# A change to a kernel

A Trainium2 kernel in raw Bass. Each change is traced through the code before it is run; then its result is given, and at the end why.

## The inputs

From the reference program:

~~~python
D_MODEL = 1024
BATCH = 1
SEQ = 256
DEPTH = 2
N_MEM = 256
D_FF = 2816
EPS = 1e-6
GLA_HEADS = 4
GLA_DK = D_MODEL // 2 // GLA_HEADS
GLA_DV = D_MODEL // GLA_HEADS
GLA_GATE_RANK = 16
GLA_GATE_TAU = 16.0
GLA_CHUNK = 64
MLA_HEADS = 8
MLA_Q_RANK = 384
MLA_KV_RANK = 256
MLA_NOPE = 128
MLA_ROPE = 64
MLA_DV = 128
ROPE_BASE = 10000.0
Q_BLOCK = 128
MEM_HEADS = 4
MEM_DH = 128
MEM_Q_WIDTH = MEM_HEADS * MEM_DH
MIX_WIDTH = D_MODEL + MEM_Q_WIDTH
GLA_WIDTHS = (GLA_HEADS * GLA_DK, GLA_HEADS * GLA_DK, GLA_HEADS * GLA_DV,
              GLA_GATE_RANK, GLA_HEADS * GLA_DV, MEM_Q_WIDTH)
GLA_IN = sum(GLA_WIDTHS)
GLA_SPLITS = tuple(int(c) for c in np.cumsum(GLA_WIDTHS)[:-1])
MLA_WIDTHS = (MLA_Q_RANK, MLA_KV_RANK, MLA_ROPE, MEM_Q_WIDTH)
MLA_IN = sum(MLA_WIDTHS)
MLA_SPLITS = tuple(int(c) for c in np.cumsum(MLA_WIDTHS)[:-1])
N_GLA = (DEPTH + 1) // 2
N_MLA = DEPTH // 2
RET_HEADS = 4
RET_QK_DIM = 128
RET_V_DIM = 256
MLSTM_HEADS = 4
MLSTM_QK_DIM = 128
def setup_inputs(seed=0):
    out = dict(first_inputs(seed))
    for name, value in second_inputs(seed + 1).items():
        if name != "x":
            out[name + "_2"] = value
    return out
def setup_inputs(seed=0):
    import zlib
    import numpy as np
    out = dict(_drawn_inputs(seed))
    spreads = {}
    factors = {'ffn1_norm': 3.849,
     'ffn2_norm': 5.106,
     'mix_norm': 2.693,
     'mem_norm': 8.0,
     'memq_norm': 8.0,
     'memk_norm': 8.0,
     'gla_b_alpha': 2.801,
     'gla_out_norm': 5.767,
     'mla_q_norm': 8.0,
     'mla_kv_norm': 8.0,
     'mla_qn_norm': 8.0,
     'mla_qr_norm': 8.0,
     'mla_kn_norm': 8.0,
     'mla_kr_norm': 8.0,
     'b_merge_2': 8.0,
     'conv_b_2': 8.0,
     'ret_norm_g_2': 26.29,
     'mlstm_norm_g_2': 190.991}
    for name, (base, spread) in spreads.items():
        noise = np.random.default_rng([zlib.crc32(name.encode()), seed]).standard_normal(out[name].shape)
        drawn = base * np.exp(spread * noise) if base else spread * noise
        out[name] = __import__('jax').numpy.asarray(drawn.astype(out[name].dtype))
    for name, factor in factors.items():
        out[name] = (out[name] * factor).astype(out[name].dtype)
    return out
~~~

## The kernel

This version passes the check below. Parts that the changes do not touch are left out, as marked.

~~~python
from contextlib import ExitStack
import numpy as np
import concourse.bass as bass
from concourse import mybir
F32 = mybir.dt.float32
F32R = mybir.dt.float32r
BF16 = mybir.dt.bfloat16
U32 = mybir.dt.uint32
ACT = mybir.ActivationFunctionType
ALU = mybir.AluOpType
AX_X = mybir.AxisListType.X
P = 128
T = 256
D = 1024
DT = D // P
# ... lines 16 to 20 left out
PIECES = 4
PEEL = 2
HEADS = 4
# ... lines 24 to 38 left out
PAIRS2 = IN2_SLOTS - 1
# ... lines 40 to 53 left out
PARAMS = {}
# ... lines 55 to 65 left out
for _group in ((("ones", 128), ("ident", 128)),
# ... lines 67 to 73 left out
    if "ones" in dict(_group):
        NCOMMON = _at
NCONST = max(o + w for o, w in CONSTS.values())
SECOND = ("ret_decay", "ml_mask", "cos_r", "sin_r")
def steps(*names):
    at = {name: i + 1 for i, name in enumerate(names)}
    return lambda name, n=0: n * len(names) + at[name]
def build(nc, d_slots, d_x, d_mem, d_params, d_params2, d_consts, d_lngb, d_out):
    with ExitStack() as ctx:
        def sb(name, shape, dt=F32):
            return ctx.enter_context(nc.sbuf_tensor(name, shape, dt))
        def sem(name):
            return ctx.enter_context(nc.semaphore(name))
        raw = sb("raw", [P, RING, SLOT])
        whi = sb("whi", [P, RING, SLOT], F32R)
        wlo = sb("wlo", [P, RING, SLOT], F32R)
        x = sb("x", [P, DT, T])
        sb("pad_in", [P, 8])
        in_hi = sb("in_hi", [P, 12, T], F32R)
        in_lo = sb("in_lo", [P, 12, T], F32R)
        sb("pad_params", [P, 8])
        params = sb("params", [P, NPARAM])
        params2 = sb("params2", [P, LAYERS * NPARAM2])
        consts = sb("consts", [P, NCONST])
# ... lines 98 to 103 stand in the diff
        eps = sb("eps", [P, 2])
        ps = ctx.enter_context(nc.psum_tensor("ps", [P, 8, 512], F32))
        def const(name):
            o, w = CONSTS[name]
            return consts[:, o:o + w]
        def par(name, i=0):
            o, _ = PARAMS[name]
# ... lines 111 to 114 left out
        def view(o, *shape):
            n = int(np.prod(shape))
            v = ws[:, o:o + n]
            if len(shape) == 2:
                v = v.rearrange("p (a b) -> p a b", b=shape[1])
            elif len(shape) == 3:
                v = v.rearrange("p (a b c) -> p a b c", b=shape[1], c=shape[2])
            return v
        def banks(b, n, *shape):
            v = ps[:, b:b + n, :].rearrange("p a b -> p (a b)")
            m = int(np.prod(shape))
# ... lines 126 to 135 left out
        ones, ones_half, ident = const("ones"), const("ones_half"), const("ident")
# ... lines 137 to 140 left out
        hi_ready, lo_ready, slot_used = sem("hi_ready"), sem("lo_ready"), sem("slot_used")
        consts_set = sem("consts_set")
        evicted = sem("evicted")
# ... lines 144 to 147 left out
        piece_full = [[sem(f"piece{c}_{i}") for i in range(PIECES - 1)] + [raw_full[c]] for c in range(3)]
# ... lines 149 to 166 left out
        ret_act, ret_dve, ret_pe = sem("ret_act"), sem("ret_dve"), sem("ret_pe")
        ml_act, ml_dve, ml_pe = sem("ml_act"), sem("ml_dve"), sem("ml_pe")
        hn_stats, hn_var, hn_log, hn_r = sem("hn_stats"), sem("hn_var"), sem("hn_log"), sem("hn_r")
        hn_shift, hn_done, hn_turned = sem("hn_shift"), sem("hn_done"), sem("hn_turned")
        mix_dve, acc_bank = sem("mix_dve"), sem("acc_bank")
# ... lines 172 to 177 stand in the diff
            sem("ln_sum"), sem("ln_stats"), sem("ln_mean"), sem("ln_rstd"), sem("ln_centred"))
        y_done, y_turned, tok_hi, tok_lo = sem("y_done"), sem("y_turned"), sem("tok_hi"), sem("tok_lo")
        h_turned, ln_log = sem("h_turned"), sem("ln_log")
# ... lines 181 to 187 left out
        def act_hi(act, c, r=0):
# ... lines 189 to 192 left out
            act.activation(whi[:, j], raw[:, j], ACT.Copy).then_inc(hi_ready, 1)
        def dve_lo(dve, c, r=0):
            j = c % RING
            dve.wait_ge(hi_ready, c + 1 + 3 * r)
            dve.tensor_tensor(wlo[:, j], raw[:, j], whi[:, j].bitcast(F32), ALU.subtract).then_inc(lo_ready, 1)
        def dve_narrow_lo(dve, c, n, at, r=0):
# ... lines 199 to 201 left out
            dve.tensor_tensor(hi[:, :, at:at + n], full[:, :, 0:n], hi[:, :, 0:n].bitcast(F32), ALU.subtract).then_inc(lo_ready, 1)
# ... lines 203 to 207 left out
        def act_piece_hi(act, c, i):
            act.wait_ge(piece_full[c][i], 16)
            w = slice(i * PIECE, (i + 1) * PIECE)
            act.activation(whi[:, c, w], raw[:, c, w], ACT.Copy).then_inc(hi_ready if i == PIECES - 1 else piece_hi, 1)
# ... lines 212 to 219 left out
        def pe_piece(pe, c, k):
            i, part = divmod(k, DT // PIECES)
# ... lines 222 to 230 left out
        def pe_weight(pe, out, j, o, hi, lo, start, stop, n=P):
# ... lines 232 to 270 left out
        def pe_wide(pe, outs, j, g, free=None, at=range(DT)):
            for t in range(2):
                if g == 0 and free is not None:
                    pe.wait_ge(evicted, free + t)
# ... lines 275 to 284 left out
        def pe_acc_slot(pe, j, hi, lo, first=False):
# ... lines 286 to 290 left out
        def act_split(act, src, hi):
            act.activation(hi, src, ACT.Copy).then_inc(split_hi, 1)
        def dve_split(dve, n, src, hi, lo):
            dve.wait_ge(split_hi, n + 1)
            dve.tensor_tensor(lo, src, hi.bitcast(F32), ALU.subtract).then_inc(split_lo, 1)
# ... lines 296 to 298 left out
        def act_rms_factor(act, n, sums, factor, dim, exact=False):
            act.wait_ge(rms_pe, n + 1)
            act.activation(factor, sums, ACT.Ln, scale=1.0 / dim, bias=eps[:, 0:1]).then_inc(rms_act, 1)
# ... lines 302 to 315 left out
        SQUARE_STEPS = 7
        def pool_squares(pool, n, ready, src, sq, step, done):
            first = n * (SQUARE_STEPS - 1)
            for i in range(4):
# ... lines 320 to 323 left out
                if i:
                    pool.wait_ge(step, first + 2 * i)
                    pool.tensor_tensor(sq[:, 0:2], sq[:, 0:2], v, ALU.add).then_inc(done if i == 3 else step, 1)
# ... lines 327 to 339 left out
        def ffn_banks(f):
            up0, sums = (3, 6) if is_first(f) else (6, 3)
            return banks(up0, 1, 512), banks(sums, 1, T)
        def pair(v):
            return v.rearrange("p (a b) -> p a b", a=2)
        def pe_ffn(pe, f, c, r3, parts=None, between=None):
# ... lines 346 to 355 left out
            def down(i, s, i3, hi, lo, first=False):
                pe.wait_ge(lo_ready, c + s + 1 + 3 * r3 + 3 * i3)
                pe.wait_ge(ffn_hl, fb + i + 1)
                pe_acc_slot(pe, (c + s) % RING, lambda kk: hi[:, kk], lambda kk: lo[:, kk], first).then_inc(slot_used, 1)
# ... lines 360 to 400 left out
        def act_first_hi(act, c, u):
            j = c % RING
            act.wait_ge(raw_full[j], 16 * (c // RING + 1))
            act.activation(first_hi(u), raw[:, j], ACT.Copy).then_inc(hi_ready, 1)
        def dve_first_lo(dve, c, u):
            j = c % RING
            dve.wait_ge(hi_ready, c + 1)
            dve.tensor_tensor(first_lo(u), raw[:, j], first_hi(u).bitcast(F32), ALU.subtract).then_inc(lo_ready, 1)
# ... lines 409 to 416 left out
        def act_tok_hi(act, m, t):
            for h in range(2):
                act.wait_ge(y_turned, 4 * m + 2 * t + h + 1)
                src = turn_bank(m, t, h).rearrange("p (a b) -> p a b", a=4)
                act.activation(in_hi[:, 4 * h:4 * h + 4, t * P:(t + 1) * P], src, ACT.Copy).then_inc(tok_hi, 1)
        def dve_tok_lo(dve, m, t):
            for h in range(2):
# ... lines 424 to 426 left out
                dve.tensor_tensor(in_lo[:, k, a], src, in_hi[:, k, a].bitcast(F32), ALU.subtract).then_inc(tok_lo, 1)
# ... lines 428 to 462 left out
        def pe_down_part(pe, j, hi, lo, t, h, first=False):
# ... lines 464 to 542 left out
        def act_ffn_in_tile(act, gain, k):
            act.activation(in_hi[:, k], x[:, k], ACT.Copy, scale=par(gain, k)).then_inc(fin_hi, 1)
# ... lines 545 to 565 left out
        def act_ffn(act, f, c, r3, normed, after_first=None, then=None):
# ... lines 567 to 576 left out
            def hidden_hi(i, used, hi):
                act.wait_ge(ffn_mul, fb + i + 1)
                if used is not None:
                    act.wait_ge(slot_used, used + c + 3 * r3)
                act.activation(flat(hi), hidden, ACT.Copy).then_inc(ffn_hh, 1)
# ... lines 582 to 601 left out
            else:
                act.wait_ge(h_turned, f - 3)
                act.activation(flat(h_hi), ps[:, 3, :], ACT.Copy).then_inc(ffn_hh, 1)
# ... lines 605 to 629 left out
        def dve_ffn(dve, f, c, r3, normed, before_last=None, then=None):
            fb = f * FPAIRS
            def gate(i, gate_slots, src):
                if normed:
                    dve.wait_ge(slot_used, gate_slots + c + 3 * r3)
                    dve.wait_ge(ffn_silu, fb + i)
                    dve.tensor_tensor(pair(gate_n), pair(src), bcast(stat[:, :], 2), ALU.mult).then_inc(ffn_gate, 1)
                    dve.wait_ge(ffn_silu, fb + i + 1)
                    dve.tensor_tensor(pair(silu_t), pair(silu_t), bcast(stat[:, :], 2), ALU.mult).then_inc(ffn_scaled, 1)
            def mul(i, up_slots, src=up_ps):
# ... lines 640 to 647 left out
                else:
                    dve.tensor_tensor(pair(hidden), pair(silu_t), src, ALU.mult).then_inc(ffn_mul, 1)
            def hidden_lo(i, hi, lo):
                dve.wait_ge(ffn_hh, fb + i + 1)
                src = ps[:, 3, :] if isinstance(i, int) and i == 0 and not normed else hidden
                dve.tensor_tensor(flat(lo), src, flat(hi).bitcast(F32), ALU.subtract).then_inc(ffn_hl, 1)
# ... lines 654 to 697 left out
        AP_, AD, AA = steps("scores", "turned", "out"), steps("max", "neg", "recip", "probs0", "probs1"), steps("exp", "copied")
# ... lines 699 to 737 left out
        def dve_att_max(dve, n, b, probs):
            row_max, neg_max, _, _ = att_rows(n)
# ... lines 740 to 750 left out
        def act_att_exp(act, n, b, probs):
            _, neg_max, row_sum, _ = att_rows(n)
# ... lines 753 to 760 left out
        def dve_att_scale(dve, n, probs):
            _, _, row_sum, row_rec = att_rows(n)
# ... lines 763 to 796 left out
        def pe_head_norm(pe, n, sq, sums=head_sums, mat=None, squares=None):
# ... lines 798 to 873 left out
        def act_mem(act, c, n, e):
            def evict(s):
                if s % 2 == 0:
                    act.wait_ge(wide_half, W_MEM[n] + s // 2 + 1)
                else:
                    act.wait_ge(slot_used, c + s + 1)
                src = ps[:, 4 + (e + s) % 3, :]
                if s < 2:
                    act.activation(flat(mem_k)[:, 512 * s:512 * s + 512], src, ACT.Copy).then_inc(evicted, 1)
                else:
                    act.activation(mem_v[:, s - 2], src, ACT.Copy).then_inc(evicted, 1)
# ... lines 885 to 936 left out
        E_MEM, E_IN, E_B2 = (0, 18), (4, 22), 27
        W_MEM, W_GLA, W_B2, W_LAYER2 = (0, 6), 2, 8, 8
        assert E_IN[0] + 14 == E_MEM[1] and E_IN[1] + MLA_IN_SLOTS == E_B2
        GA = steps("low", "abs", "exp", "log", "en", "e", "e_last", "e_b", "decay")
# ... lines 941 to 1062 left out
        def act_gla(act):
            c = L0_IN
            def used(s):
                act.wait_ge(slot_used, c + s + 1)
            def copy(s, out, func=ACT.Copy):
                act_hi(act, c + s + 2)
                used(s)
                src = ps[:, 4 + (E_IN[0] + s - 1) % 3, :]
                act.activation(out, src if len(out.shape) == 2 else pair(src), func).then_inc(evicted, 1)
# ... lines 1072 to 1101 left out
            act.wait_ge(evicted, E_IN[0] + S_V - 1)
# ... lines 1103 to 1148 left out
        def dve_gla(dve):
            def lo(s):
                dve_lo(dve, L0_IN + s + 2)
# ... lines 1152 to 1162 left out
            dve.scalar_tensor_tensor(g_z, g_z, 0.0, g_t0, ALU.min, ALU.subtract).then_inc(gla_dve, 1)
            dve.wait_ge(gla_dve, GD("min"))
            dve.tensor_tensor_scan(g_b, const("chunk_scan"), g_z, 0.0, ALU.mult, ALU.add).then_inc(gla_dve, 1)
            dve.wait_ge(gla_dve, GD("scan"))
            dve.tensor_tensor(chunks(g_t0), chunks(g_b), last_of(g_b, GLA_C // 2 - 1), ALU.subtract).then_inc(gla_dve, 1)
# ... lines 1168 to 1170 left out
            dve.wait_ge(evicted, E_IN[0] + S_QM - 1)
# ... lines 1172 to 1174 left out
            dve.tensor_tensor(chunks(g_t0), last_of(g_b, GLA_C - 1), chunks(g_b), ALU.subtract).then_inc(gla_dve, 1)
# ... lines 1176 to 1182 left out
            dve.wait_ge(gla_act, GA("decay"))
# ... lines 1184 to 1202 left out
            dve.wait_ge(gla_pe, GP("scores"))
# ... lines 1204 to 1230 left out
            def gated(t, pair_):
                dve.wait_ge(evicted, E_IN[0] + S_R + 2 * pair_ + t)
# ... lines 1233 to 1245 left out
            gated(1, 0).then_inc(gla_dve, 1)
            gated(0, 1)
            lo(14)
            gated(1, 1).then_inc(gla_dve, 1)
# ... lines 1250 to 1303 left out
        def pe_mla(pe):
            c = L1_IN
            def run(a, b):
                for s in range(a, b):
                    pe.wait_ge(lo_ready, c + s + 1)
                    pe.wait_ge(evicted, E_IN[1] + s - 2)
                    pe_pair(pe, ps[:, 4 + (E_IN[1] + s) % 3, :], (c + s) % RING, MIX_AT).then_inc(slot_used, 1)
            pe.wait_ge(lo_ready, c + 1)
            pe.wait_ge(evicted, E_IN[1] - 2)
# ... lines 1313 to 1317 left out
            def latent_sums(out, group):
                k0, n, _, dim = group
# ... lines 1320 to 1324 left out
            def chunk(i):
# ... lines 1326 to 1328 left out
                if i >= 2:
                    pe.wait_ge(mla_dve, MD(f"copy{i - 2}"))
                j = (c + u) % RING
                if i in TOK:
                    places = KV_AT if i < 2 else CQ_AT
                    for t in range(2):
                        o, a = out[:, t * 512:(t + 1) * 512], slice(t * P, (t + 1) * P)
                        for k, at in enumerate(places):
                            first = k * 1024 + 512 * i if i < 2 else k * 512
# ... lines 1338 to 1356 left out
            def sums(i):
                pe_head_norm(pe, RMS_CHUNK, m_sq[i % 2], chunk_sums(i), ones_half, (mla_sq, i + 1))
            def turn_chunk(i):
                pe.wait_ge(mla_dve, MD(f"copy{i}"))
# ... lines 1361 to 1365 left out
            def scores(n):
# ... lines 1367 to 1402 left out
            pe.matmul(kv_sums, const("rope_swap"), m_kr, start=True, stop=True).then_inc(mla_turn, 1)
            pe.wait_ge(split_lo, SPLIT_LAT + 1)
            chunk(0)
            pe.wait_ge(evicted, E_B2)
# ... lines 1407 to 1452 left out
        def act_mla(act):
            c = L1_IN
            def copy(s):
                act.wait_ge(slot_used, c + s + 1)
                act.activation(flat(m_in[:, 2 * s:2 * s + 2]), ps[:, 4 + (E_IN[1] + s) % 3, :], ACT.Copy).then_inc(evicted, 1)
# ... lines 1458 to 1464 left out
            def keep(i):
                act.wait_ge(tok_turned, TOK.index(i) + 1)
                act.activation(CHUNKS[i][0], chunk_sums(i), ACT.Copy, scale=par(CHUNKS[i][1])).then_inc(tok_kept, 1)
            def value(t):
                wait_chunk(act, 5 + t)
                act.activation(m_v[:, t], chunk_ps(5 + t), ACT.Copy).then_inc(mla_act, 1)
            def square(i):
# ... lines 1472 to 1474 left out
                else:
                    act.wait_ge(mla_dve, MD(f"copy{i}"))
# ... lines 1477 to 1480 left out
            def turned(n):
# ... lines 1482 to 1498 left out
            act.wait_ge(evicted, E_IN[1] + 2)
# ... lines 1500 to 1506 left out
            act.wait_ge(evicted, E_IN[1] + 4)
# ... lines 1508 to 1515 left out
            act.wait_ge(evicted, E_B2)
# ... lines 1517 to 1555 left out
        def dve_mla(dve):
            c = L1_IN
            c = L1_UP
            def copy(i):
                wait_chunk(dve, i)
                dve.tensor_copy(CHUNKS[i][0], chunk_ps(i)).then_inc(mla_dve, 1)
# ... lines 1562 to 1604 left out
            dve.tensor_tensor(m_kr_t, kv_sums, const("sin_m"), ALU.mult).then_inc(mla_dve, 1)
            dve.tensor_tensor(m_kr, m_kr, const("cos_m"), ALU.mult).then_inc(mla_dve, 1)
# ... lines 1607 to 1629 left out
            dve.tensor_tensor(m_qr_t, banks(0, 2, 4, T), bcast(const("sin_m"), 4), ALU.mult).then_inc(mla_dve, 1)
            scale_tok(4)
            dve.tensor_tensor(m_qr, m_qr, bcast(const("cos_m"), 4), ALU.mult).then_inc(mla_dve, 1)
# ... lines 1633 to 1643 left out
                if n < 6:
                    scale(n + 1)
                dve_lo(dve, L1_OUT + n)
# ... lines 1647 to 1653 stand in the diff
        ROW_I, ROW_F, ROW_B, ROW_M, ROW_E = range(5)
        ROW_A = ROW_I
# ... lines 1656 to 1679 stand in the diff
        hn_v, hn_scale, hn_bias, l_rd = (sb(f"hn_{name}", [P, 8]) for name in ("v", "scale", "bias", "rd"))
        def dve_head_stats(dve, n, rd=None):
            for t in range(2):
                for h in range(HEADS):
                    last = dve.bn_stats(hn_parts[:, 4 * t + h], head_out(t, h))
# ... lines 1685 to 1690 left out
            if rd is None:
# ... lines 1692 to 1745 left out
        def dve_ln_add(dve, l, i, v, new, t, part):
            dve.scalar_tensor_tensor(v, v, DEEP_ALPHA, new, ALU.mult, ALU.add).then_inc(ln_sum, 1)
            dve.wait_ge(ln_sum, LN_SUMS * l + i)
            dve.bn_stats(ln_parts6[:, t, 6 * part:6 * part + 6], v).then_inc(ln_stats, 1)
# ... lines 1750 to 1755 left out
        def dve_ln_tok(dve, l, which, t, stats, parts):
# ... lines 1757 to 1762 left out
            for h in range(2):
                v = x_tok[:, t, h]
                dve.scalar_tensor_tensor(v, v, ln_mv[:, t, 0:1], g[:, h], ALU.subtract, ALU.mult).then_inc(ln_centred, 1)
            dve.wait_ge(ln_rstd, q + 1)
            for h in range(2):
# ... lines 1768 to 1785 stand in the diff
        def pair2(s):
            return s - (s > S_GATES)
        def bank2(s):
            return ps[:, 4 + (E_B2 + pair2(s)) % 3, :]
# ... lines 1790 to 1797 left out
        def layer2_pe(pe, l):
            r3 = l * (LAYER2_SLOTS // RING)
            er = l * PAIRS2
            sp = SPLIT_B2 + l * SPLITS2
            def run(a, b):
                for s in range(a, b):
                    pe.wait_ge(lo_ready, B2 + s + 1 + 3 * r3)
                    pe.wait_ge(evicted, E_B2 + pair2(s) - 2 + er)
                    pe_pair(pe, bank2(s), (B2 + s) % RING).then_inc(slot_used, 1)
            def wide(a, g):
                pe.wait_ge(lo_ready, B2 + a + g + 1 + 3 * r3)
                pe_wide(pe, (bank2(a), bank2(a + 1)), (B2 + a + g) % RING, g, E_B2 + pair2(a) - 2 + er)
            n = 2 * l
            pe.wait_ge(evicted, E_B2 + er - 1)
            pe_first_pair(pe, (bank2(S_RV0), bank2(S_RV0 + 1)), 2 * l, B2 + 3 * r3, True)
            run(S_RQK, S_GATES)
            pe.wait_ge(lo_ready, B2 + S_GATES + 1 + 3 * r3)
            for k in range(DT):
                last = pe_narrow(pe, (B2 + S_GATES) % RING, k, k)
            last.then_inc(slot_used, 1)
# ... lines 1818 to 1828 stand in the diff
                    o = 256 + 8 * i + 4 * t
                    last = pe.matmul(ps[:, 7, o:o + 4], rows[0:4, row, t * P:(t + 1) * P], ident[0:4, 0:4],
                                     start=True, stop=True, skip_group_check=True)
            last.then_inc(ml_pe, 1)
            run(S_MQK + 1, S_MV)
            for s in (S_MV, S_MV + 2):
                wide(s, 0)
                wide(s, 1)
            pe.wait_ge(hn_done, n + 1)
            wide(S_RG, 0)
# ... lines 1839 to 1849 stand in the diff
            run(S_GA, S_GB + 2)
            pe.wait_ge(ret_dve, TD("gated", l))
# ... lines 1852 to 1870 left out
            for i in proj(B2_RET, 0, RET_AT, parts({0: 1, 4: 2, 6: 3})):
                if i == 0:
                    pe.wait_ge(evicted, E_B2 + PAIRS2 + er)
                    pe.wait_ge(ml_dve, LD("gated", l))
# ... lines 1875 to 1881 left out
            for k in range(DT):
                ready(k)
                w = slice(k * 256, k * 256 + 256)
                for t in range(2):
                    o, a = ps[:, 0, t * 256:(t + 1) * 256], slice(t * P, (t + 1) * P)
# ... lines 1887 to 1900 left out
            out_tile(2, 1).then_inc(slot_used, 1)
            out_tile(3, 1, 4, lambda: pe_turn_y(pe, 2 * l + 1, 0)).then_inc(slot_used, 1)
# ... lines 1903 to 1908 stand in the diff
            def ml_gain(k):
                return par2(l, "ml_g", k)
            def used(s):
# ... lines 1912 to 1922 stand in the diff
                p = slice(2 * (s - S_RQK), 2 * (s - S_RQK) + 2)
                act.activation(r_qk[:, p], pair(bank2(s)), ACT.Copy)
                act.activation(r_swap[0:64, p], pair(bank2(s))[64:128], ACT.Copy)
                act.activation(r_swap[64:128, p], pair(bank2(s))[0:64], ACT.Copy).then_inc(evicted, 1)
            def merge_gate(s, out, i):
                used(s)
                for m in range(2):
                    last = act.activation(out[:, 2 * i + m], pair(bank2(s))[:, m], ACT.Sigmoid,
                                          bias=par2(l, "b_merge", (8 if out is gate_b else 0) + 2 * i + m))
                last.then_inc(evicted, 1)
            def conv_silu(g):
                act.wait_ge(ml_dve, LD(f"conv{g}_3", l))
# ... lines 1935 to 1937 left out
            def wide(s, q, t, out, func=ACT.Copy):
                if t:
                    used(s + 1)
                else:
                    act.wait_ge(wide_half, W_B2 + W_LAYER2 * l + q + 1)
                act.activation(out[:, t, 512 * (q % 2):512 * (q % 2) + 512], bank2(s + t), func).then_inc(evicted, 1)
# ... lines 1944 to 1947 left out
            act_tok_hi(act, 2 * l, 1)
            used(S_RV0)
# ... lines 1950 to 1955 stand in the diff
            used(S_GATES)
            b_if = par2(l, "b_if")
            act.activation(rows[0:4, ROW_I], ps[0:4, 7, 0:T], ACT.Identity, bias=b_if[0:4]).then_inc(ml_act, 1)
# ... lines 1959 to 1977 stand in the diff
            copy(S_MQK + 2, l_qk[:, 4:6])
            copy(S_MQK + 3, l_qk[:, 6:8])
            act_log_exp(act)
            act_head_r(act, n)
            hi(S_MV)
            act_head_norm(act, n, r_o)
            hi(S_MV + 1)
            wide(S_MV, 2, 0, l_v)
            wide(S_MV, 2, 1, l_v)
# ... lines 1987 to 1997 stand in the diff
                s, out, func = (S_RG, S_RG + 2, S_MO, S_MO + 2)[i], (r_g, l_og)[i // 2], (ACT.Silu, ACT.Sigmoid)[i // 2]
# ... lines 1999 to 2004 stand in the diff
            act_log_exp(act)
            act_head_r(act, n + 1)
# ... lines 2007 to 2017 left out
            used(S_GB + 3)
# ... lines 2019 to 2056 left out
        def layer2_dve(dve, l):
            r3 = l * (LAYER2_SLOTS // RING)
            er = l * PAIRS2
            n = 2 * l
            sp = SPLIT_B2 + l * SPLITS2
            def lo(s):
                dve_lo(dve, B2 + s + 2, r3)
            def turn(p):
                v, w = r_qk[:, 2 * p:2 * p + 2], r_swap[:, 2 * p:2 * p + 2]
                dve.wait_ge(evicted, E_B2 + pair2(S_RQK) + p + 1 + er)
                dve.tensor_tensor(v, v, bcast(const("cos_r"), 2), ALU.mult).then_inc(ret_dve, 1)
                dve.tensor_tensor(w, w, bcast(const("sin_r"), 2), ALU.mult).then_inc(ret_dve, 1)
                dve.wait_ge(ret_dve, TD(f"sin{p}", l))
                dve.tensor_tensor(v, v, w, ALU.add).then_inc(ret_dve, 1)
            def conv(g):
                dve.wait_ge(evicted, E_B2 + pair2(S_MQK) + g + 1 + er)
                for d in range(4):
                    if d:
                        dve.wait_ge(ml_dve, LD(f"conv{g}_{d - 1}", l))
                    for m in (2 * g, 2 * g + 1):
                        w = par2(l, "conv_w", 8 * (3 - d) + m)
                        if d == 0:
                            last = dve.tensor_scalar(l_c[:, m], l_qk[:, m], w, None, ALU.mult)
                        else:
                            last = dve.scalar_tensor_tensor(l_c[:, m, d:T], l_qk[:, m, 0:T - d], w, l_c[:, m, d:T],
                                                            ALU.mult, ALU.add)
                    last.then_inc(ml_dve, 1)
# ... lines 2084 to 2090 left out
                dve_entry(dve, 1, 1)
            else:
                dve_ln2_add(dve, l - 1, 1, 0)
# ... lines 2094 to 2102 stand in the diff
                else:
                    lo(2 + p)
                turn(p)
            lo(6)
# ... lines 2107 to 2112 stand in the diff
            dve.wait_ge(ml_dve, LD("logf", l))
            dve.tensor_tensor_scan(rows[0:4, ROW_B], ones_row, rows[0:4, ROW_F], 0.0,
                                   ALU.mult, ALU.add).then_inc(ml_dve, 1)
            dve.wait_ge(ml_dve, LD("b", l))
            dve.tensor_tensor(rows[0:4, ROW_A], rows[0:4, ROW_I], rows[0:4, ROW_B], ALU.subtract).then_inc(ml_dve, 1)
            dve.wait_ge(ml_dve, LD("a", l))
            dve.tensor_tensor_scan(rows[0:4, ROW_M], rows[0:4, ROW_A], rows[0:4, ROW_A], 0.0, ALU.max, ALU.max)\
                .then_inc(ml_dve, 1)
# ... lines 2121 to 2131 stand in the diff
            lo(11)
            conv(1)
            lo(12)
            dve.wait_ge(ret_pe, TP("out", l))
# ... lines 2136 to 2138 left out
            conv(2)
            lo(14)
            conv(3)
# ... lines 2142 to 2144 left out
            dve.wait_ge(ml_act, LA("aT", l))
            mask = const("ml_mask")
            for h in range(HEADS):
                dve.scalar_tensor_tensor(scores2[:, h, 0:P], m_all[:, h, P:T], a_t[:, 4 + h:5 + h], mask[:, 0:P],
                                         ALU.subtract, ALU.max)
                last = dve.scalar_tensor_tensor(scores2[:, h, P:384], m_all[:, h, :], a_t[:, h:h + 1], mask[:, P:384],
# ... lines 2151 to 2161 stand in the diff
            dve.tensor_tensor(r_o, r_o, r_g, ALU.mult).then_inc(ret_dve, 1)
            dve.wait_ge(ret_dve, TD("gated", l))
            lo(22)
            lo(23)
            dve.wait_ge(ml_pe, LP_("out", l))
            dve.scalar_tensor_tensor(l_rd[:, :], den, -1.0, e_t, ALU.mult, ALU.max).then_inc(ml_dve, 1)
            dve.wait_ge(ml_dve, LD("neg_den", l))
            dve.tensor_tensor(l_rd[:, :], den, l_rd[:, :], ALU.max).then_inc(ml_dve, 1)
            dve.wait_ge(ml_dve, LD("denom", l))
            dve.reciprocal(l_rd[:, :], l_rd[:, :]).then_inc(ml_dve, 1)
            dve.wait_ge(ml_dve, LD("recip", l))
# ... lines 2173 to 2178 left out
            dve.wait_ge(evicted, E_B2 + pair2(S_GA) + er)
            dve.wait_ge(hn_done, n + 2)
            dve.tensor_tensor(l_o, l_o, l_og, ALU.mult).then_inc(ml_dve, 1)
# ... lines 2182 to 2187 left out
            def ret_out(i):
                v = gate_a[:, 2 * i:2 * i + 2]
                dve.wait_ge(slot_used, B2_RET + i + 1 + 3 * r3)
                dve.wait_ge(evicted, E_B2 + pair2(S_GB) + er)
                dve.tensor_tensor(v, v, pair(ps[:, i, :]), ALU.mult).then_inc(mix_dve, 1)
            def mix(i):
                v, w = gate_a[:, 2 * i:2 * i + 2], gate_b[:, 2 * i:2 * i + 2]
                dve.wait_ge(slot_used, B2_ML + i + 1 + 3 * r3)
                dve.wait_ge(evicted, E_B2 + PAIRS2 + er)
                dve.tensor_tensor(w, w, pair(ps[:, 4 + i, :]), ALU.mult).then_inc(mix_dve, 1)
# ... lines 2198 to 2259 left out
        def layer2_pool(pool, l):
            sp = SPLIT_B2 + l * SPLITS2
            pool.wait_ge(ml_dve, LD("m", l))
            pool.dma_start(m_dram[l], rows[0:4, ROW_M, :]).then_inc(m_stored, 16)
            pool.wait_ge(m_stored, 16 * (l + 1))
            pool.dma_start(m_all, m_dram[l].rearrange("h t -> (h t)").unsqueeze(0).to_broadcast([P, HEADS * T])
                           .rearrange("p (h t) -> p h t", h=HEADS)).then_inc(m_loaded, 16)
            pool.wait_ge(ml_dve, LD("gated", l))
# ... lines 2268 to 2282 left out
        def _(sp):
# ... lines 2284 to 2312 left out
        def _(pool):
# ... lines 2314 to 2328 left out
        def _(act):
            def act_x_tok(e):
                e.wait_ge(x_turned, 1)
                e.activation(x[:, :, :].rearrange("p a b -> p (a b)"), banks(0, 4, 2048), ACT.Copy).then_inc(x_tok_set, 1)
            act.wait_ge(consts_set, 3)
            act.activation(stat[:, 0:1], eps[:, 0:1], ACT.Copy)
# ... lines 2335 to 2342 left out
            for n, (f1, m, f2, out) in enumerate(STAGES):
# ... lines 2344 to 2348 left out
                if n == 0:
                    act_gla(act)
                else:
# ... lines 2352 to 2357 stand in the diff
                layer2_act(act, l)
        @block.vector
        def _(dve):
# ... lines 2361 to 2363 left out
            dve.memset(ones, 1.0).then_inc(consts_set, 1)
# ... lines 2365 to 2395 left out
        def _(pe):
# ... lines 2397 to 2447 left out
    before = (i[:, None] <= i[None]).astype(f)
# ... lines 2449 to 2472 left out
def kernel(**inputs):
# ... lines 2474 to 2477 left out
    for n in range(2):
        slots += _ffn(a["ffn1_w_gate"][n], a["ffn1_w_up"][n], a["ffn1_w_down"][n])
        slots += _wides(a["mem_w_kv"][n])
        if n == 0:
            w = a["gla_w_in"][0]
            q, k, v, low, r, qm = np.split(w, (512, 1024, 2048, 2064, 3088), axis=1)
            low = np.concatenate([low, np.zeros((1024, 240), np.float32)], axis=1)
# ... lines 2485 to 2520 left out
        for name, src in (("ffn1_norm", "ffn1_norm"), ("ffn2_norm", "ffn2_norm"), ("mix_norm", "mix_norm"),
                          ("mem_norm", "mem_norm"), ("memq", "memq_norm"), ("memk", "memk_norm")):
# ... lines 2523 to 2548 left out
~~~

## The check

Each version is built for the chip and then run in the instruction-level simulator with its race detector on. The run must end, and the outputs must be finite and agree with the reference within bounds. A version can fail by a data race, a semaphore race, a deadlock, NaN or inf, wrong values, a read of memory that it has not written, or a refusal by the build. The simulator fills memory that was never written with NaN and refuses most reads of bytes that still belong to an earlier tile.

## Change 1, to the kernel above

~~~diff
--- before.py
+++ after.py
@@ -98,6 +98,15 @@
         ws_at = -(-nc.sbuf_base // 32) * 32
         ws = sb("ws", [P, 9 * 2048])
         first_w = nc.alloc_sbuf_tensor_at("first_w", [P, 4, SLOT], F32R, offset=ws_at + 10240 * 4)
+        vr_hi = nc.alloc_sbuf_tensor_at("vr_hi", [P, 2, 1024], F32R, offset=ws_at + 12288 * 4)
+        vr_lo = nc.alloc_sbuf_tensor_at("vr_lo", [P, 2, 1024], F32R, offset=ws_at + 8192 * 4)
+        pr_hi = nc.alloc_sbuf_tensor_at("pr_hi", [P, 4, 384], F32R, offset=ws_at + 6144 * 4)
+        pr_lo = nc.alloc_sbuf_tensor_at("pr_lo", [P, 4, 384], F32R, offset=ws_at + 14336 * 4)
+        vl_hi = nc.alloc_sbuf_tensor_at("vl_hi", [P, 2, 1024], F32R, offset=ws_at + 14336 * 4)
+        vl_lo = nc.alloc_sbuf_tensor_at("vl_lo", [P, 2, 1024], F32R, offset=ws_at + 4096 * 4)
+        pl_hi = nc.alloc_sbuf_tensor_at("pl_hi", [P, 4, 384], F32R, offset=ws_at + 8192 * 4)
+        pl_lo = nc.alloc_sbuf_tensor_at("pl_lo", [P, 4, 384], F32R, offset=ws_at + 0)
+        one_r = sb("one_r", [P, 2], F32R)
         zeros = sb("zeros", [P, 512], BF16)
         stat = sb("stat", [P, T])
         small = sb("small", [P, 64])
@@ -172,6 +181,7 @@
         x_turned, x_tok_set = sem("x_turned"), sem("x_tok_set")
         down_half, out_half = sem("down_half"), sem("out_half")
         wide_half = sem("wide_half")
+        v_high, v_low, p_high, p_low = sem("v_high"), sem("v_low"), sem("p_high"), sem("p_low")
         key_sq, key_sums, key_log, key_factor = sem("key_sq"), sem("key_sums"), sem("key_log"), sem("key_factor")
         key_scaled, key_turned, key_kept = sem("key_scaled"), sem("key_turned"), sem("key_kept")
         ln_sum, ln_stats, ln_mean, ln_rstd, ln_centred = (
@@ -1647,7 +1657,7 @@
             dve_lo(dve, L1_OUT + 7)
         r_qk, r_g, l_qk, l_og = view(0, 8, T), view(2048, 2, 1024), view(4096, 8, T), view(6144, 2, 1024)
         gate_a, gate_b = view(8192, 8, T), view(10240, 8, T)
-        r_v, l_v = view(12288, 2, 1024), view(14336, 2, 1024)
+        r_v, l_v = view(8192, 2, 1024), view(4096, 2, 1024)
         scores2 = view(16384, HEADS, 384)
         r_swap = view(16384, 8, T)
         rows = sb("rows", [36, 5, T])
@@ -1656,24 +1666,31 @@
         m_all = view(10240, HEADS, T)
         m_dram = nc.dram_tensor("m_rows", (LAYERS, HEADS, T), F32, kind="Internal").ap()
         ones_row = ones[0:4, 0:1].to_broadcast([4, T])
-        def pe_scores2(pe, q, k):
+        def pe_scores2(pe, q, k, done):
             for h in range(HEADS):
                 pe.matmul(ps[:, h, 0:P], k[:, h, P:T], q[:, h, P:T], start=True, stop=True, skip_group_check=True)
                 last = pe.matmul(ps[:, h, P:384], k[:, h, 0:P], q[:, h, :], start=True, stop=True, skip_group_check=True)
-            return last
+                if h % 2:
+                    last.then_inc(done, 1)
         def head_out(t, h):
             return ps[:, 2 * t + h // 2, (h % 2) * 256:(h % 2 + 1) * 256]
-        def pe_values2(pe, v, sums=None):
-            def both(t, h, w, first, done, tk):
-                last = pe.matmul(head_out(t, h), w, v[:, tk, h * 256:(h + 1) * 256], start=first, stop=done,
-                                 skip_group_check=True)
+        def pe_values2(pe, low, p_hi, p_lo, v_hi, v_lo, sums=None):
+            def both(t, h, k, first, done, tk):
+                o, w, v = head_out(t, h), slice(k * P, (k + 1) * P), slice(h * 256, (h + 1) * 256)
+                pe.matmul(o, p_hi[:, h, w], v_hi[:, tk, v], start=first, stop=False, skip_group_check=True)
+                pe.matmul(o, p_hi[:, h, w], v_lo[:, tk, v], start=False, stop=False, skip_group_check=True)
                 if sums is not None:
-                    last = pe.matmul(sums(t, h), w, ones[:, 0:1], start=first, stop=done, skip_group_check=True)
+                    pe.matmul(sums(t, h), p_hi[:, h, w], one_r[:, :], start=first, stop=False, skip_group_check=True)
+                last = pe.matmul(o, p_lo[:, h, w], v_hi[:, tk, v], start=False, stop=done, skip_group_check=True)
+                if sums is not None:
+                    last = pe.matmul(sums(t, h), p_lo[:, h, w], one_r[:, :], start=False, stop=done, skip_group_check=True)
                 return last
             for h in range(HEADS):
-                both(0, h, scores2[:, h, P:2 * P], True, True, 0)
-                both(1, h, scores2[:, h, 2 * P:384], True, False, 0)
-                last = both(1, h, scores2[:, h, 0:P], False, True, 1)
+                if h % 2 == 0:
+                    pe.wait_ge(p_low, low + h // 2 + 1)
+                both(0, h, 1, True, True, 0)
+                both(1, h, 2, True, False, 0)
+                last = both(1, h, 0, False, True, 1)
             return last
         hn_parts = sb("hn_parts", [P, 8, 6])
         hn_mv = sb("hn_mv", [P, 8, 2])
@@ -1768,18 +1785,20 @@
                 v = x_tok[:, t, h]
                 dve.wait_ge(ln_centred, 2 * q + h + 1)
                 dve.scalar_tensor_tensor(v, v, ln_r[:, t:t + 1], b[:, h], ALU.mult, ALU.add).then_inc(y_done, 1)
-        TD = steps(*(f"{s}{p}" for p in range(4) for s in ("cos", "sin", "turned")), "scores", "gated")
-        TP = steps("scores", "out")
+        TD = steps(*(f"{s}{p}" for p in range(4) for s in ("cos", "sin", "turned")), "scores0", "scores1", "gated")
+        TP = steps("scores0", "scores1", "out")
         r_q, r_k = r_qk[:, 0:4], r_qk[:, 4:8]
         r_o = view(12288, 2, 1024)
         LA = steps("i", "f", "i_low", "f_low", "abs", "exp", "log", "en", "aT", "conv0", "conv1", "conv2", "conv3", "decays")
-        LD = steps("i_sum", "f_sum", "logf", "b", "a", "m", "nm", *(f"conv{g}_{d}" for g in range(4) for d in range(4)), "x", "scores",
+        LD = steps("i_sum", "f_sum", "logf", "b", "a", "m", "nm", *(f"conv{g}_{d}" for g in range(4) for d in range(4)), "x", "scores0", "scores1",
                    "neg_den", "denom", "recip", "gated")
-        LP_ = steps("aT", "scores", "out")
+        LP_ = steps("aT", "scores0", "scores1", "out")
         l_c, l_o = r_qk, r_g
         l_q, l_k = l_c[:, 0:4], l_c[:, 4:8]
         a_t, e_t = small[:, 48:56], small[:, 56:64]
-        den = ps[:, 7, 272:280]
+        den_ps = ps[:, 7, 272:288].rearrange("p (g c) -> p g c", c=2)
+        den = den_ps[:, :, 0]
+        V_LAYER = 4
         XD = steps("ret0", "ret1", "ret2", "ret3", *(f"{s}{i}" for i in range(4) for s in ("ml", "mix")))
         RET_AT, ML_AT = (8, 9, 10, 11, 0, 1, 2, 3), (4, 5, 6, 7, 8, 9, 10, 11)
         S_RV0, S_RQK, S_GATES, S_RV2, S_MQK, S_MV, S_RG, S_MO, S_GA, S_GB = 0, 2, 6, 7, 9, 13, 17, 21, 25, 29
@@ -1818,11 +1837,10 @@
             wide(S_RV2, 0)
             wide(S_RV2, 1)
             pe.wait_ge(ret_dve, TD("turned3", l))
-            pe_scores2(pe, r_q, r_k).then_inc(ret_pe, 1)
+            pe_scores2(pe, r_q, r_k, ret_pe)
             run(S_MQK, S_MQK + 1)
-            pe.wait_ge(ret_dve, TD("scores", l))
-            pe.wait_ge(evicted, E_B2 + pair2(S_MQK) + er)
-            pe_values2(pe, r_v).then_inc(ret_pe, 1)
+            pe.wait_ge(v_low, V_LAYER * l + 2)
+            pe_values2(pe, 4 * l, pr_hi, pr_lo, vr_hi, vr_lo).then_inc(ret_pe, 1)
             pe.wait_ge(ml_act, LA("en", l))
             for i, row in enumerate((ROW_A, ROW_E)):
                 for t in range(2):
@@ -1839,11 +1857,11 @@
             wide(S_RG, 1)
             wide(S_RG + 2, 0)
             pe.wait_ge(ml_act, LA("decays", l))
-            pe_scores2(pe, l_q, l_k).then_inc(ml_pe, 1)
+            pe_scores2(pe, l_q, l_k, ml_pe)
             wide(S_RG + 2, 1)
             wide(S_MO, 0)
-            pe.wait_ge(ml_dve, LD("scores", l))
-            pe_values2(pe, l_v, lambda t, h: den[:, 4 * t + h:4 * t + h + 1]).then_inc(ml_pe, 1)
+            pe.wait_ge(v_low, V_LAYER * (l + 1))
+            pe_values2(pe, 4 * l + 2, pl_hi, pl_lo, vl_hi, vl_lo, lambda t, h: den_ps[:, 4 * t + h]).then_inc(ml_pe, 1)
             wide(S_MO, 1)
             wide(S_MO + 2, 0)
             wide(S_MO + 2, 1)
@@ -1903,6 +1921,7 @@
             pe_ffn_tok(pe, l + 4, B2_FFN + 3 * r3, 2 * l + 1, 2 * l + 2 if l < LAYERS - 1 else None)
         def layer2_act(act, l):
             r3 = l * (LAYER2_SLOTS // RING)
+            er = l * PAIRS2
             n = 2 * l
             def ret_gain(k):
                 return par2(l, "ret_g", k)
@@ -1912,11 +1931,16 @@
                 act.wait_ge(slot_used, B2 + s + 1 + 3 * r3)
             def hi(s):
                 act_hi(act, B2 + s + 2, r3)
-            def copy(s, out, func=ACT.Copy):
+            def value_hi(s, q, v, hi_):
+                w = slice(512 * (q % 2), 512 * (q % 2) + 512)
+                act.wait_ge(evicted, E_B2 + pair2(s) + 2 + er)
+                act.activation(hi_[:, :, w], v[:, :, w], ACT.Copy).then_inc(v_high, 1)
+            def evict(s, out):
+                used(s)
+                act.activation(out, pair(bank2(s)), ACT.Copy).then_inc(evicted, 1)
+            def copy(s, out):
                 hi(s)
-                used(s)
-                src = bank2(s) if len(out.shape) == 2 else pair(bank2(s))
-                act.activation(out, src, func).then_inc(evicted, 1)
+                evict(s, out)
             def copy_turned(s):
                 hi(s)
                 used(s)
@@ -1950,6 +1974,7 @@
             wide(S_RV0, 0, 0, r_v)
             hi(S_RV0 + 1)
             wide(S_RV0, 0, 1, r_v)
+            value_hi(S_RV0, 0, r_v, vr_hi)
             for i in range(4):
                 copy_turned(S_RQK + i)
             hi(S_GATES)
@@ -1959,19 +1984,24 @@
             act.activation(rows[0:4, ROW_F], ps[32:36, 7, 0:T], ACT.Identity, bias=b_if[32:36]).then_inc(ml_act, 1)
             act.activation(rows[0:4, ROW_B], ps[64:68, 7, 0:T], ACT.Copy).then_inc(ml_act, 1)
             act.activation(rows[0:4, ROW_M], ps[96:100, 7, 0:T], ACT.Copy).then_inc(ml_act, 1)
+            hi(S_RV2)
             act.wait_ge(ml_dve, LD("f_sum", l))
             act.activation(rows[0:4, ROW_E], rows[0:4, ROW_F], ACT.Abs).then_inc(ml_act, 1)
             act.wait_ge(ml_act, LA("abs", l))
             act.activation(rows[0:4, ROW_E], rows[0:4, ROW_E], ACT.Exp, scale=-1.0).then_inc(ml_act, 1)
             act.wait_ge(ml_act, LA("exp", l))
             act.activation(rows[0:4, ROW_E], rows[0:4, ROW_E], ACT.Ln, bias=1.0).then_inc(ml_act, 1)
-            hi(S_RV2)
             act.wait_ge(ml_dve, LD("nm", l))
             act.activation(rows[0:4, ROW_E], rows[0:4, ROW_B], ACT.Exp).then_inc(ml_act, 1)
             hi(S_RV2 + 1)
             wide(S_RV2, 1, 0, r_v)
             wide(S_RV2, 1, 1, r_v)
-            copy(S_MQK, l_qk[:, 0:2])
+            value_hi(S_RV2, 1, r_v, vr_hi)
+            hi(S_MQK)
+            for i in range(2):
+                act.wait_ge(ret_dve, TD(f"scores{i}", l))
+                act.activation(pr_hi[:, 2 * i:2 * i + 2], scores2[:, 2 * i:2 * i + 2], ACT.Copy).then_inc(p_high, 1)
+            evict(S_MQK, l_qk[:, 0:2])
             act.wait_ge(ml_pe, LP_("aT", l))
             act.activation(small[:, 48:64], ps[:, 7, 256:272], ACT.Copy).then_inc(ml_act, 1)
             copy(S_MQK + 1, l_qk[:, 2:4])
@@ -1987,11 +2017,13 @@
             hi(S_MV + 2)
             conv_silu(0)
             hi(S_MV + 3)
+            value_hi(S_MV, 2, l_v, vl_hi)
             conv_silu(1)
             wide(S_MV + 2, 3, 0, l_v)
             wide(S_MV + 2, 3, 1, l_v)
             conv_silu(2)
             conv_silu(3)
+            value_hi(S_MV + 2, 3, l_v, vl_hi)
             act.wait_ge(ml_dve, LD("x", l))
             act.activation(scores2, scores2, ACT.Exp, scale=-1.0).then_inc(ml_act, 1)
             for i in range(4):
@@ -1999,6 +2031,11 @@
                 hi(s)
                 hi(s + 1)
                 wide(s, 4 + i, 0, out, func)
+                if i == 1:
+                    for part in range(2):
+                        w = slice(2 * part, 2 * part + 2)
+                        act.wait_ge(ml_dve, LD(f"scores{part}", l))
+                        act.activation(pl_hi[:, w], scores2[:, w], ACT.Copy).then_inc(p_high, 1)
                 wide(s, 4 + i, 1, out, func)
             hi(S_GA)
             merge_gate(S_GA, gate_a, 0)
@@ -2094,9 +2131,19 @@
                 dve_tok_lo(dve, 2 * l, 0)
                 dve_ln2_add(dve, l - 1, 1, 1)
                 dve_ln_tok(dve, l - 1, 1, 1, 12, 2)
+            def value_lo(q, v, hi_, lo_):
+                w = slice(512 * (q % 2), 512 * (q % 2) + 512)
+                dve.wait_ge(v_high, V_LAYER * l + q + 1)
+                dve.tensor_tensor(lo_[:, :, w], v[:, :, w], hi_[:, :, w].bitcast(F32), ALU.subtract).then_inc(v_low, 1)
+            def probs_lo(i, hi_, lo_):
+                for part in range(2):
+                    w = slice(2 * part, 2 * part + 2)
+                    dve.wait_ge(p_high, 4 * l + 2 * i + part + 1)
+                    dve.tensor_tensor(lo_[:, w], scores2[:, w], hi_[:, w].bitcast(F32), ALU.subtract).then_inc(p_low, 1)
             dve_tok_lo(dve, 2 * l, 1)
             lo(0)
             lo(1)
+            value_lo(0, r_v, vr_hi, vr_lo)
             for p in range(4):
                 if 2 + p + 2 == S_GATES:
                     dve_narrow_lo(dve, B2 + S_GATES, 36, 64, r3)
@@ -2107,6 +2154,7 @@
             dve.wait_ge(ml_act, LA("f_low", l))
             dve.tensor_tensor(rows[0:4, ROW_I], rows[0:4, ROW_I], rows[0:4, ROW_B], ALU.add).then_inc(ml_dve, 1)
             dve.tensor_tensor(rows[0:4, ROW_F], rows[0:4, ROW_F], rows[0:4, ROW_M], ALU.add).then_inc(ml_dve, 1)
+            lo(7)
             dve.wait_ge(ml_act, LA("log", l))
             dve.scalar_tensor_tensor(rows[0:4, ROW_F], rows[0:4, ROW_F], 0.0, rows[0:4, ROW_E], ALU.min, ALU.subtract)\
                 .then_inc(ml_dve, 1)
@@ -2121,11 +2169,14 @@
             dve.wait_ge(ml_dve, LD("m", l))
             dve.scalar_tensor_tensor(rows[0:4, ROW_B], rows[0:4, ROW_B], -1.0, rows[0:4, ROW_M], ALU.mult, ALU.subtract)\
                 .then_inc(ml_dve, 1)
-            lo(7)
             lo(8)
-            dve.wait_ge(ret_pe, TP("scores", l))
-            dve.tensor_tensor(scores2, ps[:, 0:4, 0:384], const("ret_decay").rearrange("p (h c) -> p h c", h=HEADS), ALU.mult)\
-                .then_inc(ret_dve, 1)
+            value_lo(1, r_v, vr_hi, vr_lo)
+            decay = const("ret_decay").rearrange("p (h c) -> p h c", h=HEADS)
+            for i in range(2):
+                w = slice(2 * i, 2 * i + 2)
+                dve.wait_ge(ret_pe, TP(f"scores{i}", l))
+                dve.tensor_tensor(scores2[:, w], ps[:, w, 0:384], decay[:, w], ALU.mult).then_inc(ret_dve, 1)
+            probs_lo(0, pr_hi, pr_lo)
             lo(9)
             lo(10)
             conv(0)
@@ -2151,11 +2202,17 @@
                                                 ALU.subtract, ALU.max)
             last.then_inc(ml_dve, 1)
             lo(17)
+            value_lo(2, l_v, vl_hi, vl_lo)
             lo(18)
+            value_lo(3, l_v, vl_hi, vl_lo)
             lo(19)
             lo(20)
-            dve.wait_ge(ml_pe, LP_("scores", l))
-            dve.scalar_tensor_tensor(scores2, ps[:, 0:4, 0:384], 128 ** -0.5, scores2, ALU.mult, ALU.mult).then_inc(ml_dve, 1)
+            for i in range(2):
+                w = slice(2 * i, 2 * i + 2)
+                dve.wait_ge(ml_pe, LP_(f"scores{i}", l))
+                dve.scalar_tensor_tensor(scores2[:, w], ps[:, w, 0:384], 128 ** -0.5, scores2[:, w], ALU.mult, ALU.mult)\
+                    .then_inc(ml_dve, 1)
+            probs_lo(1, pl_hi, pl_lo)
             lo(21)
             dve.wait_ge(evicted, E_B2 + pair2(S_MO) + er)
             dve.wait_ge(hn_done, n + 1)
@@ -2352,6 +2409,7 @@
                     act_mla(act)
                 act_ffn_in(act, f"ffn2_norm{n}", x_tile(2 * n + 1))
                 act_ffn(act, 2 * n + 1, f2, 0, True, act_x_tok if n else None)
+            act.activation(one_r[:, :], ones[:, 0:2], ACT.Copy)
             act.wait_ge(consts2_loaded, 16)
             act.wait_ge(consts_loaded, 32)
             for l in range(LAYERS):
~~~

### Trace

1. Hunks in order.
   - Allocations: aliases in `ws` (float offsets) are vr_hi 12288–14336, vr_lo 8192–10240, pr_hi 6144–7680, pr_lo 14336–15872, vl_hi 14336–16384, vl_lo 4096–6144, pl_hi 8192–9728 and pl_lo 0–1536. `one_r` is new.
   - Semaphores: v_high, v_low, p_high, p_low.
   - Views: r_v moves to 8192, l_v to 4096.
   - `pe_scores2` increments twice; `pe_values2` uses F32R hi/lo products; the sums get two columns.
   - Steps TD, TP, LD, LP_ gain scores0/scores1; den becomes strided over bank 7, columns 272–288.
   - PE: new waits on v_low and p_low.
   - ACT: `value_hi`, `evict`/`copy`, an earlier hi(S_RV2), p_high copies.
   - DVE: `value_lo`, `probs_lo`, lo(7) moved, split score products.
   - Before layer 2: write of one_r.

2. Step counts. `if h % 2: last.then_inc(done, 1)` fires at h=1 and h=3. ret_pe per layer: 2 + 1 = 3 = len(TP). ml_pe: aT 1 + 2 + out 1 = 4 = len(LP_). TD: 12 + 2 + 1 = 15, with DVE giving two score increments and gated. LD gains one and the DVE loop gives two. These agree.

3. New semaphores. p_high waits are 4l+2i+part+1: for l=0 they are 1,2 then 3,4; for l=1 5,6,7,8. ACT produces two in the retention part and two inside `if i == 1`, in that order. PE waits p_low 4l+1, 4l+2, then 4l+3, 4l+4. v_low waits are 4l+2 and 4l+4 against four `value_lo` calls. Each has one producing queue, so no other increment can meet a wait.

4. `value_hi` evicted counts, pair2(s)+2: S_RV0 gives 2; S_RV2=7 gives 8 (2+4+2); S_MV=13 gives 14; S_MV+2 gives 16. Each equals ACT's own evictions up to that call, so all are met.

5. PSUM accumulation. Could a `start=True` clear an open group? In head_out, banks 0 and 2 serve h=0 and then h=1; head 0 is finished at `both(1, h, 0, False, True, 1)` before head 1 starts. For the sums in bank 7, the t=0 group closes within one `both`, and the t=1 pair of calls is adjacent. PSUM start clears the bank's bits and not its data, so finished columns survive. Columns 272–288 miss 256–272, which hold aT.

6. Does PE at h=0 overwrite bank 2 while DVE still reads scores there? DVE finishes both products in its queue before `probs_lo` gives p_low, and PE waits `p_low`. The order holds.

7. Retention buffers.
   - vr_lo lies on r_v: `value_lo` subtracts element over element in place, after v_high.
   - vr_hi lies on r_o: head norm writes r_o only after ret_pe "out".
   - pr_lo is then covered by vl_hi, written by ACT after `act_head_norm(act, n, r_o)`.
   - pr_hi under l_og: written much later.
   - pl_hi over vr_lo: after retention output. gate_a later needs `used(S_GA)`, which PE reaches after the mLSTM values.
   - pl_lo over l_q/l_k: after DVE waits scores1.

   All of these close.

8. Could the moved hi/lo deadlock? ACT issues hi(S_RV2) (slot 9) before waiting f_sum; DVE issues f_sum and then lo(7) (slot 9). lo(8) (slot 10) comes after nm, and ACT's hi(S_RV2+1) comes after its wait for nm. `value_lo(1)` needs slots 7 and 8, whose lo parts (lo(5), lo(6)) are earlier. No cycle.

9. Now l_v at 4096–6144, which is exactly l_qk, `view(4096, 8, T)`. l_qk[:, m] starts at 4096+256m. The mapping of `out[:, t, 512 * (q % 2):...]` is:
   - wide(S_MV,2,0): 4096–4608, m=0,1, read by conv(0).
   - wide(S_MV,2,1): 5120–5632, m=4,5, read by conv(2).
   - wide(S_MV+2,3,0): 4608–5120, m=2,3, read by conv(1).
   - wide(S_MV+2,3,1): 5632–6144, m=6,7, read by conv(3).

   Before the change l_v stood at 14336, so no such wait was needed.

10. Is conv(3) ordered before wide(S_MV+2,3,1)? DVE's order is conv(0), lo(11), conv(1), lo(12), wait ret out, three unseen lines, conv(2), lo(14), conv(3). ACT's order is act_head_norm, hi(S_MV+1), wide(S_MV,2,0), wide(S_MV,2,1), hi(S_MV+2), conv_silu(0), hi(S_MV+3), value_hi, conv_silu(1), wide(S_MV+2,3,0), wide(S_MV+2,3,1), conv_silu(2), conv_silu(3). The wait on conv3_3 stands in conv_silu(3), after the write. conv_silu(1) proves only conv1_3.

11. Could another wait carry the order? `used(s + 1)` for s=S_MV+2 waits for slot 16, whose lo part is lo(14) (`dve_lo(dve, B2 + s + 2, r3)`). That precedes conv(3) on DVE, so it proves nothing about conv(3). The half count for q=3 rests on slots 15 and 16 too. The new v_high wait is DVE on ACT, the other direction. The body of `act_hi` is left out; its ring reuse for slot 18 concerns slot 15, lo(13).

12. Could the unseen head-norm lines carry it? lo(14) waits for hi of slot 16, which ACT issues as hi(S_MV+1) after act_head_norm. If act_head_norm waited on a DVE instruction behind lo(14), the passing version would already deadlock. So nothing it waits for lies behind conv(3), and this path is closed as a rescue.

13. wide(S_MV,2,1) against conv(2): slots 13 and 14 need only lo(11) and lo(12), before conv(2). This pair looks unordered too, though the three unseen lines leave it less certain. conv(0) and conv(1) are covered, since they precede DVE's work after ret out.

14. Size of the window: conv(3) is eight short Vector instructions after lo(14), while PE has many matmuls on slot 16 before ACT may write. The bytes may well be right in simulated time, but no semaphore holds ACT back. The engines run independently, and the Trainium skill's overview calls unsynchronised access to one memory by two of them a real hazard.

15. one_r: ACT writes it after consts_set; PE reads it only after p_low, which follows p_high from later ACT instructions in its FIFO. Two columns on either side match den_ps[:, 4t+h]. This closes.

16. Weighing: counts, accumulation and deadlock checks hold. The fault met first is ACT's write of l_v over l_qk planes that conv(2) and conv(3) still read, certain in the ordering for conv(3). The forecast is a reported data race, with wrong values only under an unlucky timing.

Verdict before the run: it fails with a data race (chance of passing: 14 in 100).

### Result

The version failed with a data race.

~~~text
RaceCondition: Single-core race (core 0)
WRITE(ws) without proper synchronization with prior op READ(ws) which is DVE instruction #724, but this WRITE is only synchronized with DVE instructions through #723.
Prior Instruction I-2908 : DVE TensorScalarPtr wait:S[evicted]>=38 out=[dt.float32@ws_set+1024:[[18432, 128], [1, 256]]] in=[dt.float32@ws_set+5120:[[18432, 128], [1, 256]], dt.float32@params2_set+44:[[146, 128], [1, 1]]] op0=AluOpType.mult reverse0=False op1=AluOpType.bypass reverse1=False apply_transpose=False is_tensor_scalar_addr=False is_scalar_tensor_tensor=False is_tensor_tensor_scan=False negate_second_output=False 
Current Instruction I-1190 : ACT Activation wait:S[slot_used]>=192 out=[dt.float32@ws_set+5120:[[18432, 128], [1, 512]]] in=[dt.float32@ps_set+2560:[[4096, 128], [1, 512]], 0, 1, 0] func=ActivationFunctionType.Copy  update:S[evicted]++1
~~~

## Trying a fix

Steps 9, 10 and 13 found it. DVE #724 waits `evicted` 38 and reads 5120, plane 4 of `l_qk`: `conv(2)` at l=0. ACT's write of 512 floats at 5120 is `wide(S_MV, 2, 1, l_v)`. It needs `conv2_3`; its twin in step 10 needs `conv3_3`.

~~~diff
--- before.py
+++ after.py
@@ -2014,4 +2014,5 @@
             hi(S_MV + 1)
             wide(S_MV, 2, 0, l_v)
+            act.wait_ge(ml_dve, LD("conv2_3", l))
             wide(S_MV, 2, 1, l_v)
             hi(S_MV + 2)
@@ -2021,4 +2022,5 @@
             conv_silu(1)
             wide(S_MV + 2, 3, 0, l_v)
+            act.wait_ge(ml_dve, LD("conv3_3", l))
             wide(S_MV + 2, 3, 1, l_v)
             conv_silu(2)
~~~

Each wait puts all four taps of its convolution before the write over their planes, in both layers. No count changes. `conv(2)` needs `evicted` 38 and `conv(3)` 39, both given earlier on ACT, and `lo(14)` needs only `hi(S_MV + 1)`, so no cycle shows. The three left-out DVE lines likely need only earlier ACT work. What remains is a fault later in the layer or in the second one, which this stop may have hidden. Chance of passing: 85 in 100.

The patched version passed the check.

In simulation, the pass bears out the forecast for both layers and shows no later fault; the patched version was not run on a chip. Both waits follow the last tap that reads the planes, so this is a cure, with every line of the change kept. It gives up any overlap of these two evictions with `conv(2)` and `conv(3)`. The `conv3_3` hunk was not tested alone. That the three left-out DVE lines need only earlier ACT work was a guess, marked likely.

## Why change 1 failed

The deciding rule is the race detector's: a write over bytes that another engine reads must be ordered after that read, and order up to the instruction before it is not enough. The Trainium skill's overview also calls unsynchronised access by two engines a real hazard, so a chip could read overwritten key inputs there (planes 4 and up, which become `l_k`; not run). Before the change `l_v` lay at 14336, apart from `l_qk`.

The trace in hindsight. Steps 9, 10, 11 and 13 decided it. Step 13 names the reported pair. Step 16 put conv(3) foremost, but the checker met conv(2) first, and this settles step 13's doubt about the three left-out lines: they give no order that reaches conv(2). The conv(3) pair was never reported; the patched version orders it by its own wait, and that this wait was needed rests on the reasoning of steps 10 and 11. Steps 11 and 12 argued around the left-out `act_hi` and `act_head_norm`. Step 14's view of timing stays not run.

To carry over. When a buffer is moved onto another's bytes, map each partial write to the planes it covers. For each one, find the order, by one wait or by a chain of waits, that puts the write after the last read of those planes on another engine. A wait placed after the write, as in `conv_silu(2)`, gives no protection.
